# A change to a kernel

A Trainium2 kernel in raw Bass. Each change is traced through the code before it is run; then its result is given, and at the end why.

## The inputs

From the reference program:

~~~python
D_MODEL = 1024
BATCH = 1
SEQ = 1024
DEPTH = 2
CHUNK = 64
N_EVEN = (DEPTH + 1) // 2
N_ODD = DEPTH // 2
A_HEADS = 8
A_KV_HEADS = 2
A_HEAD_DIM = 64
A_WINDOW = 128
A_WIN_CHUNKS = A_WINDOW // CHUNK
ROPE_THETA = 10000.0
B_HEADS = 4
B_HEAD_DIM = 128
B_CONV = 4
NORM_EPS = 1e-6
C_WIDTH = D_MODEL
C_HEADS = 4
C_BLOCK = C_WIDTH // C_HEADS
C_CONV = 4
C_EXP = 8.0
N_GROUPS = 4
EXPERTS_PER_GROUP = 8
N_EXPERTS = N_GROUPS * EXPERTS_PER_GROUP
TOP_K_INNER = 2
D_EXPERT = 512
MOE_BLOCK = 128
DN_ALPHA = (2.0 * DEPTH) ** 0.25
DN_BETA = (8.0 * DEPTH) ** -0.25
LN_EPS = 1e-5
A_Q = A_HEADS * A_HEAD_DIM
A_KV = A_KV_HEADS * A_HEAD_DIM
B_W = B_HEADS * B_HEAD_DIM
HYB_IN = A_Q + 2 * A_KV + 4 * B_W + 2 * B_HEADS
HYB_MIX = A_Q + B_W
HYB_SPLITS = [A_Q, A_Q + A_KV, A_Q + 2 * A_KV, A_Q + 2 * A_KV + 3 * B_W,
              A_Q + 2 * A_KV + 4 * B_W, A_Q + 2 * A_KV + 4 * B_W + B_HEADS]
kernel_name = "hybrid_swa_deltanet_rglru_hmoe"
F32 = jnp.float32
~~~

The reference program's inputs, by name, type and shape:

~~~text
x: float32 [1, 1024, 1024]
positions: int32 [1, 1024]
hyb_w_in: float32 [1, 1024, 2824]
hyb_sinks: float32 [1, 8]
hyb_conv_w: float32 [1, 4, 1536]
hyb_a_log: float32 [1, 4]
hyb_dt_bias: float32 [1, 4]
hyb_norm_g: float32 [1, 128]
hyb_w_out: float32 [1, 1024, 1024]
rec_w_in: float32 [1, 1024, 2048]
rec_conv_w: float32 [1, 4, 1024]
rec_conv_b: float32 [1, 1024]
rec_w_a: float32 [1, 4, 256, 256]
rec_b_a: float32 [1, 1024]
rec_w_x: float32 [1, 4, 256, 256]
rec_b_x: float32 [1, 1024]
rec_lambda: float32 [1, 1024]
rec_w_out: float32 [1, 1024, 1024]
moe_rg_w: float32 [2, 1024, 4]
moe_rg_b: float32 [2, 4]
moe_re_w: float32 [2, 1024, 32]
moe_re_b: float32 [2, 32]
moe_w_gate: float32 [2, 32, 1024, 512]
moe_w_up: float32 [2, 32, 1024, 512]
moe_w_down: float32 [2, 32, 512, 1024]
ln_g: float32 [2, 2, 1024]
ln_b: float32 [2, 2, 1024]
~~~

## The kernel

This version passes the check below. Parts that the changes do not touch are left out, as marked.

~~~python
from contextlib import ExitStack
import numpy as np
import concourse.bass as bass
from concourse import mybir
from concourse.alu_op_type import AluOpType as ALU
ACT = mybir.ActivationFunctionType
F32 = mybir.dt.float32
F32R = mybir.dt.float32r
I32 = mybir.dt.int32
AX = mybir.AxisListType.X
P = 128
SEQ = 1024
D = 1024
NT = SEQ // P
KC = D // P
# ... lines 16 to 22 left out
GROUPS, PER_GROUP = 4, 8
EXPERTS = GROUPS * PER_GROUP
ROUTES = GROUPS + EXPERTS
# ... lines 26 to 40 left out
C_ID, C_UTRI, C_USTRICT, C_ONES = 0, P, 2 * P, 3 * P
# ... lines 42 to 50 left out
N_ROW = R_ROUTE + 2 * ROUTES
def constants():
    c = np.zeros((P, N_CONST), np.float32)
    p = np.arange(P)
    i, j = p[:, None], p[None, :]
    c[:, C_ID:C_ID + P] = i == j
# ... lines 57 to 59 left out
    c[:, C_AMASK:C_AMASK + P] = np.where((i < P // 2) & (j < P // 2), -1e30, 0.0)
    half = A_HD // 2
    c[:, C_IOTA:C_IOTA + P] = j
    inv = np.float32(THETA) ** (-np.arange(half, dtype=np.float32) / np.float32(half))
    c[:, C_INV] = np.where(p % A_HD < half, -1.0, 1.0) * inv[p % half]
    for t in range(2 * NT):
        c[:, C_TOKEN + t] = t * P + p + 1
    c[:, C_STEP:C_STEP + 8] = 2 * np.arange(8)
    c[:, C_DOWN:C_DOWN + EXPERTS] = 100 - np.arange(EXPERTS)
    return c
class Steps:
    def __init__(self, eng, sem, base=0):
        self.eng, self.sem, self.base, self.n = eng, sem, base, 0
# ... lines 73 to 76 left out
def program(nc, a, out):
    ctx = ExitStack()
    with ctx:
        def sb(name, shape, dt=F32, scope=ctx):
            return scope.enter_context(nc.sbuf_tensor(name, shape, dt))
        def sb_both(name, shape, scope=ctx):
# ... lines 83 to 86 left out
        def sem(name):
            stage_sems.append(nc.alloc_semaphore(name))
            return stage_sems[-1]
# ... lines 90 to 95 left out
        ps = ctx.enter_context(nc.psum_tensor("ps", [P, 8, HALF], F32))
        h, h_r = sb_both("h", [P, NT, D])
        hT, hT_r = sb_both("hT", [P, KC, SEQ])
# ... lines 99 to 104 left out
        m = Machine(nc, a, sb, sb_both, sem, ps, h, h_r, hT, hT_r, cst, rows, gates, src_idx, dst_idx, ctl, h_dram, y_dram)
# ... lines 106 to 112 left out
        for layer in range(2):
            y = (hT, None, hT_r, None)
# ... lines 115 to 128 left out
class Machine:
    def __init__(self, nc, a, sb, sb_both, sem, ps, h, h_r, hT, hT_r, cst, rows, gates, src_idx, dst_idx, ctl, h_dram, y_dram):
        self.nc, self.a, self.sb, self.sem = nc, a, sb, sem
        self.sb_both, self.h_r, self.hT_r = sb_both, h_r, hT_r
        self.ps, self.h, self.hT, self.cst, self.rows = ps, h, hT, cst, rows
        self.gates, self.src_idx, self.dst_idx, self.ctl = gates, src_idx, dst_idx, ctl
        self.h_dram, self.y_dram = h_dram, y_dram
    def c(self, at, n=P):
        return self.cst[:, at:at + n]
# ... lines 138 to 148 left out
def hybrid(m, w_out):
    nc, a, sb, sem = m.nc, m.a, m.sb, m.sem
# ... lines 151 to 153 left out
    scope = ExitStack()
    with scope:
# ... lines 156 to 162 left out
        attnT = m.hT[:, 4:8, :]
# ... lines 164 to 168 left out
        with inner:
# ... lines 170 to 172 left out
            project(m, qT, kT, v_tok, z, bkq, bkq_r, vb, vb_r, beta, g_raw)
# ... lines 174 to 177 left out
def project(m, qT, kT, v_tok, z, bkq, bkq_r, vb, vb_r, beta, g_raw):
    nc, a, sb, sem, ps, hT = m.nc, m.a, m.sb, m.sem, m.ps, m.hT
    scope = ExitStack()
    with scope:
# ... lines 182 to 217 left out
        PI = float(np.float32(3.1415925))
        with nc.Block() as block:
            @block.sync
            def _(sp):
                sp.dma_start(w_vs[:], a["w_vs"]).then_inc(s_wv, 16)
                for q in range(4):
                    cols = slice(2 * q * P, 2 * (q + 1) * P)
                    sp.dma_start(hT[:, :, cols], a["xT"][:, :, cols]).then_inc(s_x[q], 16)
# ... lines 226 to 245 left out
            def _(pe):
                pe.wait_ge(s_wv, 16)
                for g in range(2 * NT):
# ... lines 249 to 257 left out
                    for c in range(KC):
                        if g == NT:
                            pe.wait_ge(z_split, c + 1)
                        if g < NT:
                            mm = pe.matmul(ps[:, g % 4, 0:P + 8], hT[:, c, cols], w_vs[:, c, :], start=(c == 0), stop=(c == KC - 1))
# ... lines 263 to 275 left out
                def after(n):
# ... lines 277 to 291 left out
                    else:
                        for t in range(NT):
                            mm = pe.transpose(ps[:, b + t // 4, (t % 4) * P:(t % 4 + 1) * P],
                                              sq[:, n % 2, t * P:(t + 1) * P], m.c(C_ID))
# ... lines 296 to 302 left out
            def _(act):
                steps = Steps(act, s_act)
                def take_w(n):
# ... lines 306 to 308 left out
                    act.activation(w_hi(n), w_ch[:, n % 2], ACT.Copy).then_inc(w_taken, 1)
                for g in range(2 * NT):
                    t = g % NT
                    if g < NT and g % 2 == 0:
# ... lines 313 to 315 left out
                        for chunks, high in x_hi_parts:
                            act.activation(high[:, :, cols], hT[:, chunks, cols], ACT.Copy).then_inc(x_taken, 1)
                    if g == NT - 2:
                        for c in range(KC):
                            act.wait_ge(s_wz[c // 4], 16)
                            act.activation(w_z_hi[:, c, :], w_z[:, c, :], ACT.Copy).then_inc(z_taken, 1)
# ... lines 322 to 325 left out
                    if g < NT:
                        steps.link(act.activation(v_tok[:, t, :], ps[:, g % 4, 0:P], ACT.Copy))
                        act.activation(small[:, t, :], ps[:, g % 4, P:P + 8], ACT.Copy).then_inc(evac, 1)
# ... lines 329 to 339 left out
                act.activation(ones[:], m.c(C_ONES), ACT.Copy).then_inc(ones_out, 1)
# ... lines 341 to 346 left out
                for n in range(N_CH):
# ... lines 348 to 352 left out
                    act.activation(raw[:, n % 2, CONV - 1:].rearrange("p (u f) -> p u f", u=2),
                                   ps[:, 2 * (n % 2):2 * (n % 2) + 2, :], ACT.Copy).then_inc(evac, 1)
# ... lines 355 to 359 left out
                    if kind != "r":
                        act.wait_ge(conv, ahead(n, "qkv") + 1)
                        if kind != "v":
# ... lines 363 to 369 left out
                            act.activation(sq_hi, sq[:, n % 2, :], ACT.Copy).then_inc(sq_taken, 1)
# ... lines 371 to 373 left out
            def _(v):
# ... lines 375 to 377 left out
                for q in range(4):
                    cols = slice(2 * q * P, 2 * (q + 1) * P)
                    v.wait_ge(proj, 2 * q + 2)
                    for k, (chunks, high) in enumerate(x_hi_parts):
                        v.wait_ge(x_taken, 2 * q + k + 1)
                        take_low(v, x_lo[:, chunks, cols], hT[:, chunks, cols], high[:, :, cols]).then_inc(x_split, 1)
# ... lines 384 to 391 left out
                two_pi = 2.0 * np.pi
                p1 = 6.28125
                p2 = float(np.float32(np.round((two_pi - p1) * 2 ** 20) / 2 ** 20))
                p3 = float(np.float32(two_pi - p1 - p2))
                magic = float(1.5 * 2 ** 23)
                for k, dst in enumerate((sin, cos)):
                    steps.link(v.tensor_scalar(turns, angle, float(np.float32(1.0 / two_pi)), 0.25 * k, ALU.mult, ALU.add))
# ... lines 399 to 403 left out
                    if k:
                        steps.link(v.tensor_scalar(dst, dst, float(np.pi / 2), None, ALU.add))
# ... lines 406 to 472 left out
def attention(m, qT, kT, v_tok, inverse, joins):
    nc, sb, sem, ps, hT = m.nc, m.sb, m.sem, m.ps, m.hT
    scope = ExitStack()
    C = P // 2
    with scope:
# ... lines 478 to 481 left out
        scored, maxed, expsink, expd = (sem(f"att_{x}") for x in ("scored", "maxed", "expsink", "exp"))
        turned, p_out, mixed, y_done = (sem(f"att_{x}") for x in ("p_turned", "p_out", "pv_done", "y_done"))
        s_dve, s_v, before = sem("att_dve"), sem("att_v_back"), sem("att_v_zero")
# ... lines 485 to 488 left out
        with nc.Block() as block:
            @block.sync
            def _(sp):
                sp.dma_start(v_back[C:, :, :], v_tok[0:C, :, :]).then_inc(s_v, 16)
                sp.dma_start(v_back[0:C, 1:, :], v_tok[C:, 0:NT - 1, :]).then_inc(s_v, 16)
# ... lines 494 to 502 left out
            def _(pool):
                pool.memset(v_back[0:C, 0, :], 0.0).then_inc(before, 1)
# ... lines 505 to 509 left out
            def _(pe):
                def scores(t):
                    if t >= 2:
                        pe.wait_ge(expd, t - 1)
                    for i in range(4):
                        for g in range(A_KV):
                            b = 64 * g
                            for half in range(2):
                                q = slice(t * P + C * half, t * P + C * (half + 1))
                                out = ps[C * half:C * (half + 1), 2 * (t % 2) + g, i * P:(i + 1) * P]
                                if t == 0 and half == 0:
                                    for part in range(2):
                                        pe.matmul(out[:, C * part:C * (part + 1)], qT[b:b + 64, i, q], kT[b:b + 64, 0:C],
                                                  start=True, stop=True)
                                else:
                                    first = t * P - C + C * half
                                    mm = pe.matmul(out, qT[b:b + 64, i, q], kT[b:b + 64, first:first + P], start=True, stop=True)
                    mm.then_inc(scored, 1)
                def turn_p(t):
# ... lines 529 to 531 left out
                    for hd in range(A_HEADS):
                        mm = pe.transpose(ps[:, 4 + hd // 4, (hd % 4) * P:(hd % 4 + 1) * P], s[:, t % 3, hd, :], m.c(C_ID))
                    mm.then_inc(turned, 1)
                def shares(t):
# ... lines 536 to 538 left out
                    for c in range(A_HEADS // 2):
                        for odd in range(2):
                            hd = 2 * c + odd
                            mm = pe.matmul(ps[C * odd:C * (odd + 1), 7, c * P:(c + 1) * P],
                                           mx[:, t % 3, 3, hd:hd + 1].to_broadcast([P, C]), m.c(C_ID), start=True, stop=True)
                    mm.then_inc(spread, 1)
                def values(t):
# ... lines 546 to 552 left out
                    for g in range(A_KV):
                        for half, v in enumerate((v_back, v_tok)):
                            for odd in range(2):
                                q = slice(C * half, C * (half + 1))
                                mm = pe.matmul(out[C * odd:C * (odd + 1), 2 * g:2 * g + 2, q], v[:, t, 64 * g:64 * g + 64],
# ... lines 558 to 568 left out
            def _(v):
                steps = Steps(v, s_dve)
                steps.link(v.tensor_scalar(below, sink, -1.0, None, ALU.mult))
                def maxima(t):
                    mt = mx[:, t % 3]
                    v.wait_ge(scored, t + 1)
# ... lines 575 to 587 left out
                def normalise(t):
# ... lines 589 to 591 left out
                    v.tensor_tensor(hT[:, 0:4, t * P:(t + 1) * P], by_head(ps[:, 6, :]), by_head(share[:, t % 2, :]), ALU.mult
# ... lines 593 to 603 left out
            def _(act):
# ... lines 605 to 616 left out
                def copy_p(t):
# ... lines 618 to 620 left out
                    act.activation(pT[:, t % 2].rearrange("p h w -> p (h w)"), ps[:, 4:6, :].rearrange("p b f -> p (b f)"),
                                   ACT.Copy).then_inc(p_out, 1)
                def copy_share(t):
# ... lines 624 to 626 left out
                    act.activation(share[:, t % 2, :], ps[:, 7, :], ACT.Copy).then_inc(share_out, 1)
# ... lines 628 to 636 left out
def delta_keys(m, bkq, kbg, kg, attnT, beta, g_raw, Gc, glast, at_dram, bt_dram, s_sys, joins, inverse):
    nc, sb, sem, ps = m.nc, m.sb, m.sem, m.ps
    scope = ExitStack()
    H = B_HEADS
    with scope:
# ... lines 642 to 652 left out
        bank = lambda b: ps[:, b, :].rearrange("p (h w) -> p h w", w=P)
        col = lambda x: x[:, :, None].to_broadcast([P, H, P])
        span = lambda t: slice(t * P, (t + 1) * P)
        with nc.Block() as block:
            @block.tensor
            def _(pe):
                pe.matmul(ps[:, 0, 0:NT * H], m.c(C_UTRI), g_raw[:].rearrange("p t h -> p (t h)"),
                          start=True, stop=True).then_inc(summed, 1)
                pe.transpose(ps[0:NT * H, 7, 0:P], beta[:].rearrange("p t h -> p (t h)"), m.c(C_ID)).then_inc(b_turned, 1)
                pe.wait_ge(gc_out, 1)
                def decays(t):
                    if t >= 2:
                        pe.wait_ge(gexp, t - 1)
                    for hd in range(H):
                        mm = pe.matmul(ps[:, 4 * (t % 2), hd * P:(hd + 1) * P],
                                       Gc[:, t, hd:hd + 1].to_broadcast([P, P]), m.c(C_ID), start=True, stop=True)
                    mm.then_inc(gb, 1)
                decays(0)
                for t in range(NT):
# ... lines 672 to 676 left out
                    for hd in range(H):
                        mm = pe.matmul(ps[:, 4 * j + 1 + hd // 2, (hd % 2) * 2 * P:(hd % 2 + 1) * 2 * P]
                                       .rearrange("p (a w) -> p a w", a=2),
                                       bkq[:, 0, hd, span(t)], bkq[:, :, hd, span(t)], start=True, stop=True)
# ... lines 681 to 685 left out
                    for hd in range(H):
                        mm = pe.transpose(ps[:, 4 * j + 3, hd * P:(hd + 1) * P], bkq[:, 0, hd, span(t)], m.c(C_ID))
                    mm.then_inc(k_turned, 1)
            @block.scalar
            def _(act):
                act.wait_ge(b_turned, 1)
                act.activation(bT[:], ps[0:NT * H, 7, 0:P], ACT.Copy).then_inc(bt_out, 1)
                act.wait_ge(gc_out, 1)
                act.activation(bg[:], Gc[:], ACT.Exp).then_inc(bg_exp, 1)
                for t in range(NT):
# ... lines 696 to 707 left out
                    act.activation(ends[:, j], g[:, :, P - 1], ACT.Copy).then_inc(gexp, 1)
# ... lines 709 to 713 left out
            def _(pool):
# ... lines 715 to 717 left out
                for t in range(NT):
# ... lines 719 to 724 left out
                    pool.tensor_tensor(bkq[:, 1, :, span(t)], bkq[:, 1, :, span(t)], expg[:, j], ALU.mult).then_inc(qg_out, 1)
            @block.vector
            def _(v):
# ... lines 728 to 737 left out
                for t in range(NT):
# ... lines 739 to 749 left out
                    v.tensor_tensor(bkq[:, 0, :, span(t)], both[:, :, 0, :], decay[:, j], ALU.mult).then_inc(at_out, 1)
                    v.tensor_tensor(attnT[:, :, span(t)], both[:, :, 1, :], decay[:, j], ALU.mult).then_inc(attn_out, 1)
# ... lines 752 to 761 left out
class Inverse:
    def __init__(self, m, scope, at_dram, bt_dram, t_dram, s_sys, s_inv):
        sb, sem = m.sb, m.sem
# ... lines 765 to 799 left out
    def turn(self, act):
        act.wait_ge(self.ready, 1)
        act.activation(self.A[:], self.T[:].rearrange("p i c -> p c i"), ACT.Copy).then_inc(self.turned, 1)
# ... lines 803 to 825 left out
def delta_net(m, z, bkq, vb, kbg, kg, attnT, beta, glast, joins, w_out):
    nc, sb, sem, ps, hT = m.nc, m.sb, m.sem, m.ps, m.hT
    scope = ExitStack()
    H = B_HEADS
    PAIRS = NT // 2
    with scope:
        def tile(name, k=2):
            return sb(name, [P, k, H, P], scope=scope)
        C = P // 2
        T, TT, C5 = joins.T, joins.TT, joins.C5
        T5, X5, X6 = (sb(x, [P, 2, H, C], scope=scope) for x in ("T5", "X5", "X6"))
        TT5 = tile("TT5")
        BLOCKS_64 = [slice(0, C), slice(C, P)]
        UPPER, LOWER = BLOCKS_64
        part = lambda b, rows, hd: ps[rows, b, hd * C:(hd + 1) * C]
        parts = lambda b, rows: ps[rows, b, 0:H * C].rearrange("p (h w) -> p h w", w=C)
# ... lines 842 to 846 left out
        bank = lambda b: ps[:, b, :].rearrange("p (h w) -> p h w", w=P)
        head = lambda b, hd: ps[:, b, hd * P:(hd + 1) * P]
        col = lambda x: x[:, :, None].to_broadcast([P, H, P])
        span = lambda t: slice(t * P, (t + 1) * P)
# ... lines 851 to 862 left out
        with nc.Block() as block:
# ... lines 864 to 873 left out
            def _(pe):
# ... lines 875 to 892 left out
                def x6(t):
                    j = t % 2
                    pe.wait_ge(t5_out, t + 1)
                    for hd in range(H):
                        mm = pe.matmul(part(XB(t), LOWER, hd), bkq[UPPER, 0, hd, t * P + C:(t + 1) * P], T5[UPPER, j, hd],
                                       start=True, stop=True)
                    mm.then_inc(x6_mm, 1)
                def t6(t):
                    j = t % 2
                    pe.wait_ge(x6_out, t + 1)
                    for hd in range(H):
                        mm = pe.matmul(part(TB(t), UPPER, hd), X6[LOWER, j, hd], TT5[LOWER, j, hd, C:], start=True, stop=True)
# ... lines 905 to 919 left out
                def write_state(t):
# ... lines 921 to 927 left out
                    for hd in range(H):
                        pe.matmul(head(OB(t), hd), bkq[:, 1, hd, span(t)], state[:, j, hd], start=True, stop=False)
                        mm = pe.matmul(head(OB(t), hd), attnT[:, hd, span(t)], v_new[:, j, hd], start=False, stop=True)
                    mm.then_inc(o_mm, 1)
                def turn_y(t):
# ... lines 933 to 935 left out
                    for hd in range(H):
                        mm = pe.transpose(head(YB, hd), o[:, t % 2, hd], m.c(C_ID))
# ... lines 938 to 961 left out
            def _(v):
                steps = Steps(v, s_dve)
                v.memset(eps[:], NORM_EPS).then_inc(zeroed, 1)
                for j in range(2):
                    v.memset(TT5[LOWER, j, :, 0:C], 0.0)
                v.memset(state[:, 0], 0.0).then_inc(s_out, 1)
                def scale(t, mm, rows, dst, done):
                    v.wait_ge(mm, t + 1)
                    by_row = beta[rows, t, :, None].to_broadcast([rows.stop - rows.start, H, C])
# ... lines 971 to 978 left out
                def join_last(t):
                    v.wait_ge(t6_mm, t + 1)
                    v.tensor_scalar(TT5[UPPER, t % 2, :, C:], parts(TB(t), UPPER), -1.0, None, ALU.mult).then_inc(t6_out, 1)
# ... lines 982 to 1023 left out
            def _(act):
                act.wait_ge(zeroed, 1)
                act.wait_ge(s_norm, 16)
                def copy_uw(t):
# ... lines 1028 to 1031 left out
                    act.activation(wT[:, j], bank(XB(t)), ACT.Copy)
                    act.activation(u[:, j], bank(TB(t)), ACT.Copy).then_inc(uw_out, 1)
# ... lines 1034 to 1043 left out
                def copy_y(t):
                    act.wait_ge(y_turned, t + 1)
                    act.activation(hT[:, 4:8, span(t)], bank(YB), ACT.Copy, scale=norm_g[:, 0:1]).then_inc(y_done, 1)
# ... lines 1047 to 1054 left out
def recurrent(m, gate, gate_r, w_first):
    nc, a, sb, sem, ps, hT = m.nc, m.a, m.sb, m.sem, m.ps, m.hT
    scope = ExitStack()
    with scope:
# ... lines 1059 to 1082 left out
        with nc.Block() as block:
# ... lines 1084 to 1137 left out
            def _(act):
                def take_w(n):
                    if n >= 2:
                        act.wait_ge(s_w[n % 2], 16 * (n // 2))
                    act.activation(w_hi[:, n % 2], w_ch[:, n % 2], ACT.Copy).then_inc(w_taken, 1)
                def take_branch(hd):
# ... lines 1144 to 1151 left out
                    for kt in range(2):
                        act.activation(branch[hd][kt], xr[:, 2 * hd + kt, :], ACT.Copy).then_inc(ax_taken, 1)
# ... lines 1154 to 1156 left out
                    act.activation(ax_hi[:, hd % 2], w_ax[:, :, hd], ACT.Copy).then_inc(ax_taken, 1)
                take_w(0)
                for c in range(KC):
                    act.activation(x_hi[:, c, :], hT[:, c, :], ACT.Copy).then_inc(x_taken, 1)
# ... lines 1161 to 1164 left out
                for n in range(KC):
# ... lines 1166 to 1168 left out
                    act.activation(raw[:, n % 2, CONV - 1:].rearrange("p (u f) -> p u f", u=2),
                                   ps[:, 2 * (n % 2):2 * (n % 2) + 2, :], ACT.Copy).then_inc(evac, 1)
# ... lines 1171 to 1198 left out
            def _(v):
# ... lines 1200 to 1215 left out
                for c in range(KC):
                    v.wait_ge(x_taken, c + 1)
                    take_low(v, x_lo[:, c, :], hT[:, c, :], x_hi[:, c, :]).then_inc(x_split, 1)
# ... lines 1219 to 1272 left out
def idle(m, pe, bank, n):
    for _ in range(n):
        pe.matmul(m.ps[:, bank, :], m.c(C_ID), m.cst[:, 0:HALF], start=True, stop=True)
# ... lines 1276 to 1299 left out
        v.wait_ge(self.rooted, t + 1)
        steps.link(v.reciprocal(st[:, 15:16], st[:, 14:15]))
        v.scalar_tensor_tensor(st[:, 16:17], st[:, 12:13], -1.0, st[:, 15:16], ALU.mult, ALU.mult).then_inc(self.scaled, 1)
    def normalise(self, act, t):
        x, st = self.h[:, t, :], self.stats[:, t % 2]
        act.wait_ge(self.scaled, t + 1)
        act.activation(x, x, ACT.Identity, scale=st[:, 15:16], bias=st[:, 16:17]).then_inc(self.normed, 1)
    def gain(self, v, t):
        v.wait_ge(self.normed, t + 1)
        v.tensor_tensor(self.h[:, t, :], self.h[:, t, :], self.g_row, ALU.mult).then_inc(self.gained, 1)
    def shift(self, pool, t):
        pool.wait_ge(self.gained, t + 1)
        pool.tensor_tensor(self.h[:, t, :], self.h[:, t, :], self.b_row, ALU.add).then_inc(self.ready, 1)
class Route:
    def __init__(self, m, layer, scope):
        sb = lambda x, shape: m.sb(f"{x}_rt{layer}", shape, scope=scope)
        self.lg = sb("lg", [P, NT, ROUTES])
        self.gmax = sb("gmax", [P, NT])
        self.top = sb("top", [P, 2, NT])
        self.down = sb("down", [P, 2, NT])
        self.rank = sb("rank", [P, 2, NT])
        self.one = sb("one", [P, 2, NT, EXPERTS])
        self.seen = sb("seen", [P, 3, EXPERTS])
def mix_and_route(m, layer, raw, landed, y, route, half_there):
    nc, a, sb, sem, ps, h, hT, cst = m.nc, m.a, m.sb, m.sem, m.ps, m.h, m.hT, m.cst
    scope = ExitStack()
    n_ = lambda x: f"{x}_o{layer}"
    with scope:
# ... lines 1328 to 1345 stand in the diff
        s_w = [sem(n_(f"w_in{n}")) for n in range(KC)]
        y_taken, y_split, w_taken, w_split = (sem(n_(x)) for x in ("y_taken", "y_split", "w_taken", "w_split"))
        proj, summed, varied, rooted, scaled = (sem(n_(x)) for x in ("proj", "summed", "varied", "rooted", "scaled"))
# ... lines 1349 to 1354 stand in the diff
        if half_there:
            order = [("y", 0)] + [("w", n) for n in range(KC)] + [("y", t) for t in range(1, NT)]
        LOW, HIGH = slice(0, KC // 2), slice(KC // 2, KC)
        span = lambda t: slice(t * P, (t + 1) * P)
        LAST = NT - 1
        xn = [spent[:, :, span(t)] for t in range(NT)]
        slot = [hT[:, 0:2, span(t)] for t in range(NT)]
        blk = [hT[:, 2, span(t)][:, 0:2 * EXPERTS].rearrange("p (x e) -> p x e", e=EXPERTS) for t in range(NT)]
        by_block = lambda x: x.rearrange("p (a w) -> p a w", w=P)
# ... lines 1364 to 1369 stand in the diff
        with nc.Block() as block:
            @block.gpsimd
            def _(pool):
                pool.wait_ge(s_ln, 32)
                for t in range(NT):
                    pool.wait_ge(gained, t + 1)
                    pool.tensor_tensor(h[:, t, :], h[:, t, :], ln[:, 1, :], ALU.add).then_inc(ready, 1)
            @block.sync
            def _(sp):
                for n in range(there, KC):
                    sp.dma_start(w_out[:, n, :], a["w_out"][layer][:, n, :]).then_inc(s_w[n], 16)
                residual = a["x"] if layer == 0 else m.h_dram
                for t in range(NT):
                    sp.dma_start(h[:, t, :], residual[span(t), :]).then_inc(s_h[t], 16)
                    if t == 0:
                        sp.dma_start(ln[:], a["ln"][layer, 0].partition_broadcast(P)).then_inc(s_ln, 16)
                        sp.dma_start(ln_col[:], a["ln_col"][layer]).then_inc(s_ln, 16)
                        sp.dma_start(w_route[:], a["w_route"][layer]).then_inc(s_wr, 16)
                for k in range(EARLY):
                    load_piece(sp, m, layer, 0, k, raw[:, k, :], landed[k])
                for t in range(NT):
                    sp.wait_ge(ready, t + 1)
                    sp.dma_start(m.h_dram[t * P:(t + 1) * P, :], h[:, t, :]).then_inc(stored, 16)
                sp.wait_ge(stored, 16 * NT)
            @block.tensor
            def _(pe):
                def project(t, hf, chunks):
                    cols = slice(hf * HALF, (hf + 1) * HALF)
                    for c in chunks:
                        if t == 0 and hf == 0:
                            pe.wait_ge(w_split, c + 1)
                        mm = three(pe, ps[:, 2 * (t % 2) + hf, :], (y_hi[:, c, span(t)], y_lo[:, c, span(t)]),
                                   (w_hi[:, c, cols], w_lo[:, c, cols]), c == 0, c == KC - 1)
                        if c == KC - 1:
                            mm.then_inc(proj, 1)
                def turn(t):
                    pe.wait_ge(normed, t + 1)
                    if t == LAST:
                        pe.wait_ge(high_normed, 1)
                    if t:
                        pe.wait_ge(low_out, t)
                    if t > SPLIT_FROM:
                        pe.wait_ge(high_out, t - SPLIT_FROM)
                    for c in range(KC):
                        mm = pe.transpose(ps[:, 4 + c // 4, (c % 4) * P:(c % 4 + 1) * P], xn[t][:, c, :], m.c(C_ID))
                    mm.then_inc(turned, 1)
                def logits(t):
                    pe.wait_ge(low_out, t + 1)
                    if t >= SPLIT_FROM:
                        pe.wait_ge(high_out, t - SPLIT_FROM + 1)
                    k = batch_of(t)
# ... lines 1421 to 1429 stand in the diff
                    for t in range(first, BATCHES[k].stop):
                        out = where(k, RK, 4)[:, t - first, :]
                        ones = ([route.seen[:, k - 1, :]] if k else []) + [both[:, b, :] for b in range(first, t)]
                        mm = pe.matmul(out, m.c(C_USTRICT), both[:, t, :], start=True, stop=not ones)
                        for n, x in enumerate(ones):
                            mm = pe.matmul(out, m.c(C_ONES), x, start=False, stop=(n == len(ones) - 1))
                    mm.then_inc(ranked, 1)
                def table(k):
                    pe.wait_ge(placed, k + 1)
                    for t in range(BATCHES[k].start, BATCHES[k].stop):
                        for x in range(2):
                            mm = pe.matmul(ps[:, 0, 0:EXPERTS], slot[t][:, x, :], blk[t][:, x, :],
                                           start=(t == 0 and x == 0), stop=(t == LAST and x == 1))
                    if k == 2:
                        mm.then_inc(tabled, 1)
                idle(m, pe, 7, 2 if half_there else 5)
                for t in range(NT):
                    pe.wait_ge(y_split, t + 1)
                    if t >= 2:
                        pe.wait_ge(summed, 2 * t - 2)
                    if t == 0:
                        for c in range(KC):
                            for hf in range(2):
                                project(t, hf, [c])
                    elif t == LAST:
# ... lines 1455 to 1471 stand in the diff
                idle(m, pe, 1, 2)
                turn(LAST)
                pe.wait_ge(summed, 2 * NT)
                table(0)
                logits(LAST)
                table(1)
                idle(m, pe, 1, 1)
                rank(2)
                idle(m, pe, 1, 1)
                table(2)
            @block.vector
            def _(v):
# ... lines 1484 to 1489 stand in the diff
                            v.wait_ge(y_taken, n + 1)
                            take_low(v, y_lo[:, :, span(n)], y_in[:, :, span(n)], y_hi[:, :, span(n)]).then_inc(y_split, 1)
                        else:
                            v.wait_ge(w_taken, n + 1)
                            take_low(v, w_lo[:, n, :], w_out[:, n, :], w_hi[:, n, :]).then_inc(w_split, 1)
                def normalise(t):
                    st = stats[:, t % 2]
                    v.wait_ge(s_h[t], 16)
                    for hf in range(2):
                        x = h[:, t, hf * HALF:(hf + 1) * HALF]
                        if t == LAST and hf:
                            choose(1)
                            count(1)
                        v.wait_ge(proj, 2 * t + hf + 1)
                        v.scalar_tensor_tensor(x, x, ALPHA, ps[:, 2 * (t % 2) + hf, :], ALU.mult, ALU.add).then_inc(summed, 1)
                        v.wait_ge(summed, 2 * t + hf + 1)
                        ins = v.bn_stats(st[:, 6 * hf:6 * hf + 6], x)
                    link(ins)
                    v.bn_aggr(st[:, 12:14], st[:, 0:12]).then_inc(varied, 1)
                    v.wait_ge(rooted, t + 1)
                    link(v.reciprocal(st[:, 15:16], st[:, 14:15]))
                    v.tensor_scalar(st[:, 16:17], st[:, 12:13], st[:, 15:16], -1.0, ALU.mult, ALU.mult).then_inc(scaled, 1)
                    if t == LAST:
                        v.wait_ge(scaled, t + 1)
                        v.tensor_scalar(xn[t][:, HIGH], by_block(h[:, t, :])[:, HIGH], st[:, 15:16], st[:, 16:17], ALU.mult, ALU.add
                                        ).then_inc(high_normed, 1)
                def gain(t):
                    v.wait_ge(normed, t + 1)
                    if t == LAST:
# ... lines 1519 to 1523 left out
                def evict(t):
                    v.wait_ge(turned, t + 1)
                    for c in range(4, KC):
                        ins = v.tensor_scalar(hT[:, c, span(t)], ps[:, 5, (c - 4) * P:(c - 3) * P],
                                              ln_col[:, 0, c:c + 1], ln_col[:, 1, c:c + 1], ALU.mult, ALU.add)
                    ins.then_inc(high_out, 1)
                bias = m.rows[:, R_ROUTE + layer * ROUTES:R_ROUTE + (layer + 1) * ROUTES]
                falling = cst[:, C_DOWN:C_DOWN + EXPERTS]
                def choose(k):
                    at = BATCHES[k]
# ... lines 1534 to 1537 left out
                    v.wait_ge(scored, at.stop)
                    v.tensor_tensor(lg, where(k, LG, n), bias[:, None, :].to_broadcast([P, n, ROUTES]), ALU.add).then_inc(read, 1)
# ... lines 1540 to 1559 left out
                def count(k):
                    at, seen = BATCHES[k], route.seen[:, k, :]
# ... lines 1562 to 1565 left out
                def place(k):
                    at = BATCHES[k]
                    n = at.stop - at.start
                    one, hits = route.one[:, :, at, :], cand[:, :, 0:n, :]
                    ranks = where(k, RK, n)
# ... lines 1571 to 1583 left out
                for t in range(LAST):
# ... lines 1585 to 1589 left out
                    if t == LAST - 2:
                        choose(0)
                        count(0)
                    if t == LAST - 1:
                        evict(t)
                        place(0)
                normalise(LAST)
                gain(LAST)
                evict(LAST)
# ... lines 1599 to 1603 left out
                val, none, row = ps[:, 0, 0:EXPERTS], tab[:, 0, :], tab[:, 1, :]
                link(v.tensor_scalar(none, val, 0.0, float(NOBODY), ALU.is_equal, ALU.mult))
                link(v.scalar_tensor_tensor(row, val, -1.0, none, ALU.add, ALU.add))
                link(v.tensor_scalar(none, val, float(SEQ), -float(SEQ), ALU.is_gt, ALU.mult))
                link(v.tensor_tensor(tab[:, 2, :], row, none, ALU.add))
                v.tensor_copy(m.src_idx[:, 0:EXPERTS], tab[:, 2, :])
                link(v.tensor_copy(m.dst_idx[:, 0:EXPERTS], row))
            @block.scalar
            def _(act):
                for kind, n in order:
                    if kind == "y":
                        act.activation(y_hi[:, :, span(n)], y_in[:, :, span(n)], ACT.Copy).then_inc(y_taken, 1)
                    else:
                        if n >= there:
                            act.wait_ge(s_w[n], 16)
                        act.activation(w_hi[:, n, :], w_out[:, n, :], ACT.Copy).then_inc(w_taken, 1)
                for t in range(NT):
                    st = stats[:, t % 2]
                    act.wait_ge(varied, t + 1)
                    act.activation(st[:, 14:15], st[:, 13:14], ACT.Sqrt, bias=eps[:, 0:1]).then_inc(rooted, 1)
                    act.wait_ge(scaled, t + 1)
                    some = LOW if t == LAST else slice(0, KC)
                    act.activation(xn[t][:, some], by_block(h[:, t, :])[:, some], ACT.Identity, scale=st[:, 15:16], bias=st[:, 16:17]
                                   ).then_inc(normed, 1)
                    if t == 0:
                        act.wait_ge(s_ln, 32)
                    act.wait_ge(turned, t + 1)
                    for c in range(KC if t < SPLIT_FROM else 4):
# ... lines 1632 to 1637 stand in the diff
    if k < 4:
        src, steps = w.rearrange("e (p c) f -> p (e c) f", c=KC), KC // 2
    else:
        src, steps = w.rearrange("e (c p) f -> p (e c) f", c=FC), FC // 2
    at = (k % 2) * steps
    sp.dma_start(dst.rearrange("p (c f) -> p c f", c=steps), src[:, at:at + steps, :]).then_inc(landed, 16)
class Overflow:
    def __init__(self, m, layer, route, scope):
        sb = lambda x, shape: m.sb(f"{x}_ov{layer}", shape, scope=scope)
        sem = lambda x: m.sem(f"{x}_ov{layer}")
        self.m, self.route = m, route
        spare = m.hT[:, 5, :]
        cut = lambda at, n: spare[:, at:at + n]
        self.NB = NB = TABLE - EXPERTS
        self.cand = cut(0, 2 * NT * EXPERTS).rearrange("p (x e) -> p x e", e=EXPERTS)
        self.blk = cut(512, 2 * NT * NB).rearrange("p (x e) -> p x e", e=NB)
        self.ov = cut(800, 4 * EXPERTS).rearrange("p (k e) -> p k e", e=EXPERTS)
        self.tab = cut(928, 3 * NB).rearrange("p (k e) -> p k e", e=NB)
        self.slot = m.hT[:, 2:4, :].rearrange("p a (b w) -> p (a b) w", w=P)
        self.k = sb("k", [P, 5, 2 * NT])
        self.g4 = sb("g4", [P, NT, GROUPS])
        self.vd = sb("vd", [P, 2, NT])
        self.ids = sb("ids", [1, TABLE + 1])
        self.cnt = sb("cnt", [1, NB, EXPERTS])
        self.counted, self.assigned, self.tabled, self.ready = sem("counted"), sem("assigned"), sem("tabled"), sem("ready")
        self.s_exp, self.exp_out, self.s_dve = sem("exp_in"), sem("exp_out"), sem("dve")
    def count(self, pe):
        pe.matmul(self.m.ps[:, 5, 0:EXPERTS], self.m.c(C_ONES), self.route.seen[:, 2, :], start=True, stop=True
# ... lines 1666 to 1748 left out
def expert_blocks(m, layer, raw, landed, route, out, w_next):
    nc, a, sb, sem, ps, cst, hT = m.nc, m.a, m.sb, m.sem, m.ps, m.cst, m.hT
    scope = ExitStack()
    n_ = lambda x: f"{x}_e{layer}"
    with scope:
# ... lines 1754 to 1768 left out
        x, y = hT[:, 0:2, :], hT[:, 2:4, :]
        act_g, hid = hT[:, 4, 0:F], hT[:, 4, F:2 * F]
        ring = ([raw[:, slot, :] for slot in range(EARLY)] + [more[:, slot, :] for slot in range(RAW - EARLY - 1)]
                + [hT[:, 6:8, :].rearrange("p a b -> p (a b)")])
# ... lines 1773 to 1803 left out
        with nc.Block() as block:
# ... lines 1805 to 1832 left out
            def _(pool):
                last_token, last_row = pool.to_reg(SEQ - 1), pool.to_reg(2 * SEQ - 1)
                def gather(b, j, before):
# ... lines 1836 to 1843 left out
                    pool.indirect_dma_start(x[:, j, :], None, m.h_dram, bass.IndirectOffsetOnAxis(ap=at, axis=0),
                                            bounds_check=last_token, oob_is_err=False).then_inc(gathered[j], 16)
                def scatter(b, j, before):
# ... lines 1847 to 1853 left out
                    pool.indirect_dma_start(m.y_dram, bass.IndirectOffsetOnAxis(ap=idx[:, j, 1:2], axis=0), y[:, j, :], None,
# ... lines 1855 to 1871 left out
            def _(pe):
                def turn_x(j, k):
                    pe.wait_ge(gathered[j], 16 * k)
                    for c in range(KC):
                        mm = pe.transpose(ps[:, c // 4, (c % 4) * P:(c % 4 + 1) * P], x[:, j, c::KC], m.c(C_ID))
# ... lines 1877 to 1893 left out
                def turn_hidden(b):
                    pe.wait_ge(hid_out, b + 1)
                    for c in range(FC):
                        mm = pe.transpose(ps[:, 4, c * P:(c + 1) * P], hid[:, c * P:(c + 1) * P], m.c(C_ID))
# ... lines 1898 to 1932 left out
            def _(act):
                def take(p):
# ... lines 1935 to 1937 left out
                    act.activation(w_hi[:, p.split, :], ring[p.raw], ACT.Copy).then_inc(taken, 1)
                def take_x(b, j):
                    act.wait_ge(x_turned, b + 1)
                    act.activation(x_hi[:, j].rearrange("p c w -> p (c w)"), ps[:, 0:2, :].rearrange("p b f -> p (b f)"),
                                   ACT.Copy).then_inc(x_high, 1)
                def take_hidden(b):
                    act.wait_ge(h_turned, b + 1)
                    act.activation(hid_hi[:].rearrange("p c w -> p (c w)"), ps[:, 4, :], ACT.Copy).then_inc(h_high, 1)
                def copy_y(b, j, done):
                    act.wait_ge(used, done)
                    act.wait_ge(y_free, b + 1)
                    act.activation(y[:, j, :], ps[:, 6:8, :].rearrange("p b f -> p (b f)"), ACT.Copy).then_inc(y_out, 1)
# ... lines 1950 to 2025 left out
def combine(m, layer, out, w_next, scope, y, ln, rows_there):
    nc, a, sb, sem, ps, h, hT = m.nc, m.a, m.sb, m.sem, m.ps, m.h, m.hT
    n_ = lambda x: f"{x}_c{layer}"
# ... lines 2029 to 2037 left out
    gained, ready, last_ready, turned, copied, high_out, stored, s_dve = (sem(n_(x)) for x in
        ("gained", "ready", "last_ready", "turned", "ht_out", "high_out", "stored", "dve"))
    LAST = NT - 1
    span = lambda t: slice(t * P, (t + 1) * P)
    half = lambda hf: slice(hf * HALF, (hf + 1) * HALF)
    def add_shift(pool):
        if last:
            pool.wait_ge(s_ln, 16)
            for t in range(LAST):
                pool.wait_ge(gained, t + 1)
                pool.tensor_tensor(h[:, t, :], h[:, t, :], ln[:, 1, :], ALU.add).then_inc(ready, 1)
    def transfer(sp):
# ... lines 2050 to 2062 left out
        else:
            for t in range(LAST):
                sp.wait_ge(ready, t + 1)
                sp.dma_start(out[0][span(t), :], h[:, t, :]).then_inc(stored, 16)
            for hf in range(2):
                sp.wait_ge(last_ready, hf + 1)
                sp.dma_start(out[0][span(LAST), half(1 - hf)], h[:, LAST, half(1 - hf)]).then_inc(stored, 16)
            sp.wait_ge(stored, 16 * (NT + 1))
    def mix_and_turn(pe):
# ... lines 2072 to 2082 left out
        def turn(t):
            pe.wait_ge(normed, t + 1)
            if t == LAST:
# ... lines 2086 to 2088 left out
            for c in range(KC):
                mm = pe.transpose(ps[:, 4 + 2 * (t % 2) + c // 4, (c % 4) * P:(c % 4 + 1) * P], h[:, t, c::KC], m.c(C_ID))
# ... lines 2091 to 2096 left out
        if not last:
            turn(LAST - 1)
            turn(LAST)
    def normalise(v):
# ... lines 2101 to 2103 left out
        for t in range(NT):
            for k in range(2):
                ins = v.tensor_scalar(diag[:, t, k, :], m.c(C_ID), m.gates[:, k, t:t + 1], None, ALU.mult)
# ... lines 2107 to 2109 left out
        def scale_last(st):
            v.wait_ge(scaled, NT)
            v.tensor_scalar(h[:, LAST, HALF:], h[:, LAST, HALF:], st[:, 15:16], st[:, 16:17], ALU.mult, ALU.add
# ... lines 2113 to 2133 left out
        if last:
            for n, cols in enumerate((half(1), half(0))):
                if n:
                    v.wait_ge(normed, NT)
                gain(LAST, cols)
                v.wait_ge(gained, LAST + n + 1)
                v.tensor_tensor(h[:, LAST, cols], h[:, LAST, cols], ln[:, 1, cols], ALU.add).then_inc(last_ready, 1)
        else:
            v.wait_ge(s_ln, 16)
            v.wait_ge(turned, NT)
            for c in range(4, KC):
                ins = v.tensor_scalar(hT[:, c, span(LAST)], ps[:, 7, (c - 4) * P:(c - 3) * P],
                                      ln_col[:, 0, c:c + 1], ln_col[:, 1, c:c + 1], ALU.mult, ALU.add)
            ins.then_inc(high_out, 1)
    def root_and_evict(act):
        def evict(t):
# ... lines 2150 to 2152 left out
            for c in range(KC if t < LAST else 4):
                ins = act.activation(hT[:, c, span(t)], ps[:, 4 + 2 * (t % 2) + c // 4, (c % 4) * P:(c % 4 + 1) * P],
                                     ACT.Identity, scale=ln_col[:, 0, c:c + 1], bias=ln_col[:, 1, c:c + 1])
            ins.then_inc(copied, 1)
        for t in range(NT):
# ... lines 2158 to 2161 left out
            cols = half(0) if t == LAST else slice(0, D)
# ... lines 2163 to 2166 left out
        if not last:
            evict(LAST)
    return add_shift, transfer, mix_and_turn, normalise, root_and_evict
def lay_out(x, positions, hyb_w_in, hyb_sinks, hyb_conv_w, hyb_a_log, hyb_dt_bias, hyb_norm_g,
            hyb_w_out, rec_w_in, rec_conv_w, rec_conv_b, rec_w_a, rec_b_a, rec_w_x, rec_b_x,
            rec_lambda, rec_w_out, moe_rg_w, moe_rg_b, moe_re_w, moe_re_b, moe_w_gate, moe_w_up,
            moe_w_down, ln_g, ln_b):
    def by_row(w):
        return w.reshape(P, KC, w.shape[-1])
    def tiles(w):
        return by_row(w).reshape(P, KC, -1, P).transpose(2, 0, 1, 3)
    w = hyb_w_in[0]
    q = w[:, 0:512].reshape(D, 2, 4, A_HD).transpose(0, 2, 1, 3).reshape(D, 512)
    ch = np.concatenate([q, w[:, 512:640], w[:, 768:2304]], axis=1)
    cols = lambda v: v.reshape(KC, P).T
    rec = rec_w_in[0]
    out = {
        "x": x[0],
        "xT": by_row(x[0].T),
        "positions": positions[0],
        "cst": constants(),
        "rows": np.concatenate([hyb_sinks[0], hyb_a_log[0], hyb_dt_bias[0], hyb_norm_g[0],
                                moe_rg_b[0], moe_re_b[0], moe_rg_b[1], moe_re_b[1]]),
        "w_ch": tiles(ch)[[{"r": 0, "q": 5, "k": 9, "v": 13}[kind] + i for kind, i in ORDER]],
        "w_vs": by_row(np.concatenate([w[:, 640:768], w[:, 2816:2824]], axis=1)),
        "w_z": by_row(w[:, 2304:2816]),
        "conv_w": hyb_conv_w[0].T.reshape(12, P, CONV).transpose(1, 0, 2),
        "w_out": np.stack([hyb_w_out[0], rec_w_out[0]]).reshape(2, KC, P, D).transpose(0, 2, 1, 3),
# ... lines 2195 to 2201 stand in the diff
        "norm_g": hyb_norm_g[0][:, None],
        "ln": np.stack([ln_g, ln_b], axis=2),
        "ln_mid": np.stack([ln_g[0, 1], ln_b[0, 1]]).reshape(2, P, KC).transpose(1, 0, 2),
        "ln_col": np.stack([ln_g[:, 0], ln_b[:, 0]], axis=1).reshape(2, 2, KC, P).transpose(0, 3, 1, 2),
    }
    return {k: np.ascontiguousarray(v) for k, v in out.items()}
def kernel(**inputs):
    from concourse import bacc
    from concourse.bass_utils import run_bass_kernel_spmd
    arrays = lay_out(**{k: np.asarray(v) for k, v in inputs.items()})
    nc = bacc.Bacc("TRN2", target_bir_lowering=False, num_devices=1)
    a = {k: nc.dram_tensor(f"in_{k}", v.shape, mybir.dt.from_np(v.dtype), kind="ExternalInput").ap() for k, v in arrays.items()}
    out = nc.dram_tensor("out", (1, SEQ, D), F32, kind="ExternalOutput").ap()
    program(nc, a, out)
    r = run_bass_kernel_spmd(nc, [{f"in_{k}": v for k, v in arrays.items()}], core_ids=[0])
    return r.results[0]["out"]
~~~

## The check

Each version is built for the chip and then run in the instruction-level simulator with its race detector on. The run must end, and the outputs must be finite and agree with the reference within bounds. A version can fail by a data race, a semaphore race, a deadlock, NaN or inf, wrong values, a read of memory that it has not written, or a refusal by the build. The simulator fills memory that was never written with NaN and refuses most reads of bytes that still belong to an earlier tile.

## Change 1, to the kernel above

~~~diff
--- before.py
+++ after.py
@@ -1328,18 +1328,21 @@
         w_out, w_lo = half_there if half_there else m.sb_both(n_("w_out"), [P, KC, D], scope=scope)
         there = KC // 2 if half_there else 0
         w_hi = sb(n_("w_out_hi"), [P, KC, D], F32R, scope=scope)
+        C = P // 2
         y_in, y_hi, y_lo, spent = y
         if y_hi is None:
             spent, y_hi = m.sb_both(n_("y_hi"), [P, KC, SEQ], scope=scope)
         ln = sb(n_("ln"), [P, 2, D], scope=scope)
         ln_col = sb(n_("ln_col"), [P, 2, KC], scope=scope)
-        w_route = sb(n_("w_route"), [P, KC, ROUTES], scope=scope)
+        w_route = sb(n_("w_route"), [P, KC, C], scope=scope)
         stats = sb(n_("stats"), [P, 2, 17], scope=scope)
         eps = sb(n_("eps"), [P, 1], scope=scope)
         few = sb(n_("few"), [P, 4, GROUPS + 1], scope=scope)
         score = sb(n_("score"), [P, 4, EXPERTS], scope=scope)
         both = sb(n_("both"), [P, NT, EXPERTS], scope=scope)
         cand = sb(n_("cand"), [P, 2, 4, EXPERTS], scope=scope)
+        by_route = sb(n_("by_route"), [P, 2, P], scope=scope)
+        fold = sb(n_("fold"), [P, ROUTES], scope=scope)
         tab = sb(n_("tab"), [P, 3, EXPERTS], scope=scope)
         s_wr, s_ln = sem(n_("w_route_in")), sem(n_("ln_in"))
         s_h = [sem(n_(f"h_in{t}")) for t in range(NT)]
@@ -1349,6 +1352,7 @@
         normed, high_normed, gained, ready, stored = (sem(n_(x)) for x in
             ("normed", "high_normed", "gained", "ready", "h_stored"))
         turned, low_out, high_out, scored, read = (sem(n_(x)) for x in ("turned", "low_out", "high_out", "scored", "read"))
+        routed, routed_out, folds = (sem(n_(x)) for x in ("routed", "routed_out", "folds"))
         chosen, ranked, placed, tabled, s_dve = (sem(n_(x)) for x in ("chosen", "ranked", "placed", "tabled", "dve"))
         order = [("y", 0), ("y", 1), ("w", 0), ("w", 1), ("y", 2), ("w", 2), ("w", 3), ("y", 3),
                  ("w", 4), ("w", 5), ("y", 4), ("w", 6), ("w", 7), ("y", 5), ("y", 6), ("y", 7)]
@@ -1364,6 +1368,7 @@
         BATCHES = [slice(0, 4), slice(4, 7), slice(7, 8)]
         LG, RK = slice(0, 4 * ROUTES), slice(4 * ROUTES, 4 * (ROUTES + EXPERTS))
         where = lambda k, part, n: ps[:, 6 + k % 2, part].rearrange("p (t r) -> p t r", t=4)[:, 0:n, :]
+        halves = lambda t: ps[:, 6 + t % 2, 3 * P:4 * P]
         batch_of = lambda t: 0 if t < 4 else 1 if t < LAST else 2
         SPLIT_FROM = LAST - 1
         FIRST_ROWS = len(order) - 3
@@ -1421,9 +1426,26 @@
                     if k == 2:
                         pe.wait_ge(placed, 1)
                     for c in range(KC):
-                        mm = pe.matmul(where(k, LG, 4)[:, t - BATCHES[k].start, :], hT[:, c, span(t)], w_route[:, c, :],
+                        mm = pe.matmul(where(k, LG, 4)[:, t - BATCHES[k].start, :], hT[:, c, span(t)], w_route[:, c, 0:ROUTES],
                                        start=(c == 0), stop=(c == KC - 1))
                     mm.then_inc(scored, 1)
+                def logits_by_route(t):
+                    pe.wait_ge(low_out, t + 1)
+                    if t >= SPLIT_FROM:
+                        pe.wait_ge(high_out, t - SPLIT_FROM + 1)
+                    if t >= 2:
+                        pe.wait_ge(routed_out, t - 1)
+                    for c in range(KC):
+                        mm = pe.matmul(halves(t)[C * (c % 2):C * (c % 2 + 1), :], w_route[:, c, :], hT[:, c, span(t)],
+                                       start=(c < 2), stop=(c >= KC - 2))
+                    mm.then_inc(routed, 1)
+                def fold_logits(t):
+                    k = batch_of(t)
+                    if t == 0:
+                        pe.wait_ge(folds, 1)
+                    pe.wait_ge(routed_out, t + 1)
+                    pe.matmul(where(k, LG, 4)[:, t - BATCHES[k].start, :], by_route[:, t % 2, :], fold[:], start=True, stop=True
+                              ).then_inc(scored, 1)
                 def rank(k):
                     pe.wait_ge(chosen, k + 1)
                     first = BATCHES[k].start
@@ -1455,17 +1477,22 @@
                         project(t, 0, range(KC // 2))
                         turn(t - 1)
                         project(t, 0, range(KC // 2, KC))
-                        logits(t - 1)
-                        project(t, 1, range(KC))
+                        fold_logits(t - 2)
+                        logits_by_route(t - 1)
+                        project(t, 1, range(2))
+                        fold_logits(t - 1)
+                        project(t, 1, range(2, KC))
                     else:
                         project(t, 0, range(KC))
+                        if t >= 2:
+                            fold_logits(t - 2)
                         project(t, 1, range(KC // 2))
                         turn(t - 1)
                         project(t, 1, range(KC // 2, KC))
                     if t == 1:
                         pe.wait_ge(s_wr, 16)
                     if t and t < LAST:
-                        logits(t - 1)
+                        logits_by_route(t - 1)
                     if t == LAST - 1:
                         rank(0)
                 rank(1)
@@ -1484,6 +1511,7 @@
                 steps = Steps(v, s_dve)
                 link = steps.link
                 link(v.memset(eps[:], LN_EPS))
+                v.tensor_tensor(fold[:], m.c(C_ID, ROUTES), m.c(C_ID + C, ROUTES), ALU.add).then_inc(folds, 1)
                 def split_operands(some):
                     for kind, n in some:
                         if kind == "y":
@@ -1632,6 +1660,9 @@
                         ins = act.activation(hT[:, c, span(t)], ps[:, 4 + c // 4, (c % 4) * P:(c % 4 + 1) * P], ACT.Identity,
                                              scale=ln_col[:, 0, c:c + 1], bias=ln_col[:, 1, c:c + 1])
                     ins.then_inc(low_out, 1)
+                    if t < LAST:
+                        act.wait_ge(routed, t + 1)
+                        act.activation(by_route[:, t % 2, :], halves(t), ACT.Copy).then_inc(routed_out, 1)
 def load_piece(sp, m, layer, e, k, dst, landed):
     name = ("moe_w_gate", "moe_w_up", "moe_w_down")[k // 2]
     w = m.a[name][layer, bass.ds(e, 1)]
@@ -2195,7 +2226,7 @@
         "rec_w_ch": tiles(np.concatenate([rec[:, D:], rec[:, :D]], axis=1)),
         "rec_vec": np.stack([cols(v) for v in (*rec_conv_w[0], rec_conv_b[0], rec_b_a[0], rec_b_x[0], rec_lambda[0])], axis=1),
         "w_ax": np.stack([rec_w_a[0], rec_w_x[0]]).reshape(2, 4, 2, P, 2 * P).transpose(3, 0, 1, 2, 4),
-        "w_route": np.concatenate([moe_rg_w, moe_re_w], axis=2).reshape(2, KC, P, ROUTES).transpose(0, 2, 1, 3),
+        "w_route": np.pad(np.concatenate([moe_rg_w, moe_re_w], axis=2), ((0, 0), (0, 0), (0, P // 2 - ROUTES))).reshape(2, KC, P, P // 2).transpose(0, 2, 1, 3),
         "moe_w_gate": moe_w_gate,
         "moe_w_up": moe_w_up,
         "moe_w_down": moe_w_down,
~~~

### Trace

1. The hunks in order.
- Allocations: `w_route` widens to `[P, KC, 64]`; new SBUF tensors `by_route` `[P, 2, P]` and `fold` `[P, 36]`.
- Semaphores `routed`, `routed_out`, `folds`.
- `halves(t)` = `ps[:, 6 + t % 2, 384:512]`, banks 6 and 7.
- `logits` reads `w_route[:, c, 0:ROUTES]`; new `logits_by_route` and `fold_logits` on PE.
- The PE loop calls the new pair for t = 0..6; `logits(LAST)` stays.
- DVE writes `fold` directly after the `eps` memset.
- ACT copies `halves(t)` into `by_route[:, t % 2]` for t < 7.
- `lay_out` pads `w_route` to 64 columns with zeros.

2. Shapes and values. ROUTES = 4 + 32 = 36, so the pad is 28 and the array is (2, 128, 8, 64) after the transpose, matching `w_route[:]`. `logits_by_route` has lhsT `[128, 64]`, rhs `[128, 128]` and output 64 partitions by 128 columns, at partition 0 for even c and 64 for odd c. `start=(c < 2)` opens each group once; the groups lie in quadrants 0-1 and 2-3, which the Trainium skill ("PSUM — Partial Sum Buffer") calls independent. `fold[p, r]` = id[p, r] + id[p, 64 + r], one at p = r and p = 64 + r, so `by_route.T @ fold` adds the even and odd sums per route. Both inputs start at partition 0. The arithmetic matches the old logits.

3. Columns. LG is 0:144, RK is 144:272, `halves` is 384:512, so no bytes overlap. The banks do: `where(k, ...)` uses bank 6 + k % 2 and `halves(t)` uses 6 + t % 2. Does `start=True` of one group break another? PE issues each group whole (`rank`, `fold_logits`, `logits_by_route`) and matmuls run in program order, so only bits of finished groups are cleared and their data stays.

4. Semaphore counts. PE order: iteration 1 ends with `logits_by_route(0)`. Iteration t = 2..6 runs `fold_logits(t - 2)`, `turn(t - 1)`, `logits_by_route(t - 1)`. Iteration 7 runs `turn(6)`, `fold_logits(5)`, `logits_by_route(6)`, `fold_logits(6)`. After the loop comes `logits(7)`. `scored` reaches 8 in tile order, `routed` and `routed_out` reach 7. ACT's wait `routed >= t + 1` follows `low_out`, which PE needs first; then `fold_logits(t)` waits `routed_out >= t + 1`. `turn(t)` needs `normed >= t + 1`, behind ACT's copy(t-1), which needs `logits_by_route(t - 1)`, issued in iteration t, before `turn(t)` in iteration t + 1. That chain has no cycle.

5. DVE and deadlock. `choose(0)` at t = 5 needs `scored >= 4`, from `fold_logits(3)` in iteration 5, before `proj` for tile 5's second half. `choose(1)` inside `normalise(LAST)` needs `scored >= 7`, from `fold_logits(6)`. That needs `logits_by_route(6)`, which waits `high_out >= 1` from `evict(6)`, run before `normalise(LAST)`. `fold_logits(6)` also precedes the end of `project(7, 1)`, which DVE waits for only afterwards. The waits can all be met.

6. Reuse of `by_route`. copy(t) overwrites slot t % 2, last read by `fold_logits(t - 2)`. copy(t) waits `routed >= t + 1`, raised by the last matmul of `logits_by_route(t)`, issued after `fold_logits(t - 2)` (for t = 6: fold(4) in iteration 6, route(6) in iteration 7). The Trainium skill ("TensorE: Matmul & The Clock Gate") states that matmuls finish in program order, which orders the overwrite. `halves` reuse is guarded by `routed_out >= t - 1`; `fold` by `folds`; `w_route` by `s_wr` at t = 1.

7. Banks 6 and 7, PE against ACT. copy(t) reads bank 6 + t % 2 on all 128 partitions between `routed = t + 1` and `routed_out = t + 1`. What does PE write meanwhile?
- t = 0..4: after `logits_by_route(t)` comes `project(t + 2, 0)` in banks 0-3, then `fold_logits(t)`, which waits for the copy. Earlier folds finish before `routed` rises.
- t = 5: `logits_by_route(5)` writes bank 7, ACT reads bank 7, and `rank(0)` follows into bank 6. Different banks.
- t = 6: `project(7, 1, range(2))` writes bank 3, then `fold_logits(6)` waits `routed_out >= 7`.
This pair is kept apart.

8. PE against DVE. `choose(0)` reads LG in bank 6 after `scored >= 4`. The next PE write to bank 6 is `logits_by_route(4)` (6 + 0) at the end of iteration 5. Its waits are `low_out >= 5` and `routed_out >= 3`; `turn(4)` before it waits `normed >= 5`. All follow from `normalise(4)` on DVE, which comes before `choose(0)` at t = 5. None follows from `choose(0)`, and the new function has no wait on `read`. In the other direction, `choose(0)` waits only for `fold_logits(3)`, which precedes route(4). Lines 1585-1589 are left out, so whether `normalise(5)` precedes `choose(0)` is not printed. If it does, its wait `proj >= 12` passes at the end of `project(5, 1)`, and route(4) issues right after that, so the two run close together. Either way the printed lines set no order between the PE write and the DVE read of bank 6. copy(4) on ACT, waiting only `routed >= 5`, reads bank 6 with no link to `choose(0)` either.

9. Does the same hold later? `place(0)` reads RK in bank 6 after `evict(6)` raises `high_out` to 1. `logits_by_route(6)` writes bank 6 as soon as `high_out >= 1` and `low_out >= 7`. The old `logits` carries `pe.wait_ge(placed, 1)` for k = 2, before tile 7 returns to bank 6, while old tiles 4-6 wrote bank 7. The new function writes bank 6 for t = 6 with no `placed` wait, so the write and `place(0)`'s read are released by nearly the same event. copy(6) then reads bank 6 without an order against `place(0)`.

10. Do disjoint columns excuse this? The Trainium skill's PSUM page says that two engines in one bank and quadrant collide even at different addresses, reads against reads included. The matmuls cover quadrants 0-3 of bank 6 and the DVE reads span all 128 partitions, so the conflict is real on the chip; the check lists a PSUM bank conflict as a data race.

11. Neighbours and space. The new DVE op writes `fold` and reads `cst`, touching nothing the linked `eps` memset writes; the load of `cst` lies in lines left out. SBUF grows by 8·28·4 + 1024 + 144 = 2064 bytes per partition, and the total cannot be formed from the printed lines.

12. Weighing. Values, counts and SBUF reuse close. The first fault expected is the unordered use of bank 6 by `logits_by_route(4)` and `choose(0)` in layer 0, followed by `logits_by_route(6)` and copy(6) against `place(0)`. The bytes are disjoint, so the outcome depends on the detector judging by bank, and on timing if it judges by overlap; a pass remains possible. The forecast is a PSUM bank conflict reported as a data race.

Verdict before the run: it fails with a data race (chance of passing: 36 in 100).

### Result

The version failed with a data race.

~~~text
PsumBankConflict: PSUM bank conflict (core 0): PE WRITE(ps) and the earlier DVE READ(ps) both use PSUM bank 6, partitions 0-31, and nothing orders them: the earlier instruction is DVE instruction #532 and engine PE is only synchronized with DVE instructions through #531.
Prior Instruction I-5119 : DVE TensorTensor wait:S[ranked_o0]>=1 out=[dt.float32@cand_o0_set:[[256, 128], [1, 256]]] in=[dt.float32@one_rt0_set:[[512, 128], [256, 2], [1, 128]], dt.float32@ps_set+3216:[[4096, 128], [0, 2], [1, 128]]] op=AluOpType.mult  update:S[dve_o0]++1
Current Instruction I-4819 :  PE Matmult wait:S[routed_out_o0]>=5 out=[dt.float32@ps_set+3456:[[4096, 64], [1, 128]]] in=[dt.float32@hT_set+768:[[8192, 128], [1, 128]], dt.float32@w_route_o0_set:[[512, 128], [1, 64]]] start_tensor_calc=True stop_tensor_calc=False tile_size=(128, 64) tile_position=(0, 0) 
~~~

## Trying a fix

Step 9 found this. The PE matmul at ps+3456, waiting `routed_out_o0 >= 5`, is `logits_by_route(6)`; DVE #532 at ps+3216 is `place(0)` reading RK. A repair can hold that write until `placed >= 1`, as `logits` does for k = 2; then copy(6) follows too.

~~~diff
--- before.py
+++ after.py
@@ -1436,4 +1436,6 @@
                     if t >= 2:
                         pe.wait_ge(routed_out, t - 1)
+                    if t == LAST - 1:
+                        pe.wait_ge(placed, 1)
                     for c in range(KC):
                         mm = pe.matmul(halves(t)[C * (c % 2):C * (c % 2 + 1), :], w_route[:, c, :], hT[:, c, span(t)],
~~~

`placed` orders both PE's write and copy(6) after `place(0)`. That call needs `rank(0)`, issued in iteration 6, and precedes `choose(1)`, so no cycle appears. Step 8's pair is likely ordered already: if `normalise(5)` precedes `choose(0)`, its wait `rooted >= 6` puts copy(4) first, and a `read` wait there would deadlock. The main remaining risks are that left-out order and a later bank conflict or bound. Chance of passing: 85 in 100.

The patched version passed the check.

The run confirms that `placed >= 1` orders the PE write and copy(6) after `place(0)`, and that no deadlock or later conflict follows; the patched version was not run on a chip. The patch cures the fault. It gives up the overlap of `logits_by_route(6)`, and of the matmuls queued behind it, with `place(0)`. The bank chosen in `halves` is another place to mend. The order of `normalise(5)` and `choose(0)` remains likely, since lines 1585-1589 are left out.

## Why change 1 failed

The rule is in the Trainium skill, "PSUM — Partial Sum Buffer": two engines need an order per bank and quadrant, even on disjoint columns. By that page, an overlap on a chip raises a collision error and can corrupt the read.

Before the change, tile 6's logits went to bank 7, and PE returned to bank 6 for tile 7 only after `pe.wait_ge(placed, 1)`.

The trace in hindsight. The forecast was right, but it ranked the wrong pair first. Steps 9 and 10 decided it.

Step 12 is false in "first fault expected is" as far as it names `logits_by_route(4)` and `choose(0)`: the reported pair is tile 6 and `place(0)`. That ranking came from step 8, which rested on left-out lines of the DVE loop. Step 8 is false in "Either way the printed lines set no order": if `normalise(5)` precedes `choose(0)`, its wait `rooted >= 6` needs ACT work issued after copy(4), which itself waits for `routed >= 5`. That orders both `logits_by_route(4)` and copy(4) before the read, and "so the two run close together" and "no link to `choose(0)` either" fail in the same case. The patched version adds no wait for that pair and passes, which fits this likely order.

The result settles step 12's doubt: the detector judges by bank and by missing order, not by shared bytes. Step 10 is false in "the check lists" as far as the printed check goes: it names no bank conflict, and it is the result that counts one as a data race. ACT's copy(6) against `place(0)` went unreported in the failing run; in the patched version it follows the guarded matmuls through `routed >= 7`.

To carry over. When a change places a new matmul output in spare columns of a PSUM bank already in use, work out the bank and quadrants for each loop index, list the other engines' accesses to that bank in those quadrants, and find what orders each one; a parity in `t` need not match the parity in `k` that the existing waits were written for.
